# A change to a kernel

A Trainium2 kernel in Tile for eight cores. Each change is traced through the code before it is run; then its result is given, and at the end why.

## The inputs

From the reference program:

~~~python
D_MODEL = 1024
BATCH = 1
SEQ = 1024
DEPTH = 1
CHUNK = 64
RET_HEADS = 4
RET_QK_DIM = 256
RET_V_DIM = 256
RET_QK = RET_HEADS * RET_QK_DIM
RET_V = RET_HEADS * RET_V_DIM
POOL_WINDOWS = (2, 4, 8, 16)
POOL_GROUPS = 4
POOL_GROUP_DIM = 256
POOL_WIDTH = POOL_GROUPS * POOL_GROUP_DIM
N_BRANCH = 2
IN_WIDTH = 2 * RET_QK + 2 * RET_V + POOL_WIDTH + N_BRANCH * D_MODEL
D_FF = 2816
ROPE_BASE = 10000.0
NORM_EPS = 1e-6
FFN_RES_WEIGHT = 0.5
kernel_name = "hybrid_retention_pool_macaron"
_drawn_inputs = setup_float32
def setup_float32(seed: int = 0) -> dict:
    key = jax.random.key(0)
    ks = jax.random.split(key, 20)
    f32 = jnp.float32
    def nrm(k, shape, fan_in):
        return jax.random.normal(k, shape, f32) * (fan_in ** -0.5)
    def gain(k, shape):
        return 1.0 + 0.02 * jax.random.normal(k, shape, f32)
    return {
        "x": jax.random.normal(ks[0], (BATCH, SEQ, D_MODEL), f32),
        "norm_ffn1": gain(ks[1], (DEPTH, D_MODEL)),
        "ffn1_w_in": nrm(ks[2], (DEPTH, D_MODEL, 2 * D_FF), D_MODEL),
        "ffn1_w_out": nrm(ks[3], (DEPTH, D_FF, D_MODEL), D_FF),
        "norm_mix": gain(ks[4], (DEPTH, D_MODEL)),
        "w_in": nrm(ks[5], (DEPTH, D_MODEL, IN_WIDTH), D_MODEL),
        "gate_bias": 0.02 * jax.random.normal(ks[6], (DEPTH, N_BRANCH, D_MODEL), f32),
        "pool_w": nrm(ks[7], (DEPTH, POOL_GROUPS, POOL_GROUP_DIM, POOL_GROUP_DIM), POOL_GROUP_DIM),
        "pool_scale": gain(ks[8], (DEPTH, POOL_WIDTH)),
        "w_ret_up": nrm(ks[9], (DEPTH, RET_V, D_MODEL), RET_V),
        "w_pool_up": nrm(ks[10], (DEPTH, POOL_WIDTH, D_MODEL), POOL_WIDTH),
        "w_out": nrm(ks[11], (DEPTH, D_MODEL, D_MODEL), D_MODEL),
        "norm_ffn2": gain(ks[12], (DEPTH, D_MODEL)),
        "ffn2_w_in": nrm(ks[13], (DEPTH, D_MODEL, 2 * D_FF), D_MODEL),
        "ffn2_w_out": nrm(ks[14], (DEPTH, D_FF, D_MODEL), D_FF),
        "norm_final": gain(ks[15], (D_MODEL,)),
    }
def setup_float32(seed=0):
    import zlib
    import numpy as np
    out = dict(_drawn_inputs(seed))
    spreads = {}
    factors = {'norm_ffn1': 5.562,
     'norm_mix': 3.919,
     'gate_bias': 8.0,
     'pool_scale': 20.9,
     'norm_ffn2': 21.38,
     'norm_final': 8.187}
    for name, (base, spread) in spreads.items():
        noise = np.random.default_rng([zlib.crc32(name.encode()), seed]).standard_normal(out[name].shape)
        drawn = base * np.exp(spread * noise) if base else spread * noise
        out[name] = __import__('jax').numpy.asarray(drawn.astype(out[name].dtype))
    for name, factor in factors.items():
        out[name] = (out[name] * factor).astype(out[name].dtype)
    return out
def setup_inputs():
    return {k: jnp.asarray(v).astype(jnp.bfloat16) for k, v in setup_float32(0).items()}
~~~

## The kernel

This version passes the check below. Parts that the changes do not touch are left out, as marked.

~~~python
import math
import ml_dtypes
import numpy as np
from concourse import bass, mybir
from concourse.libnrt import PhysicalAddress, logical_to_physical_core_id
from concourse.replica_groups import get_dma_mask_from_physical
BF = mybir.dt.bfloat16
F32 = mybir.dt.float32
ACT = mybir.ActivationFunctionType
ALU = mybir.AluOpType
ENG = mybir.EngineType
D = 1024
T = 256
P = 128
FF = 2816
FH = FF // 2
NJ = FH // P
KD = D // P
EPS = 1e-6
GROUPS = [list(range(8))]
W1_GROUPS = ((0, 1), (2, 3), (4, 5), (6, 7), (8, 9, 10))
def input_shard_spec():
    return {
        "x": (None, ("core_a", "core_b"), None),
        "ffn1_w_out": (None, "hbm", None),
        "ffn2_w_out": (None, "hbm", None),
        "gate_bias": (None, None, "hbm"),
        "pool_w": (None, "hbm", None, None),
        "pool_scale": (None, "hbm"),
        "w_ret_up": (None, None, "hbm"),
        "w_pool_up": (None, None, "hbm"),
        "w_out": (None, "hbm", None),
    }
# ... lines 34 to 67 left out
            def band(j_pos, i_pos):
                ig = 256 * t + i_pos
                cnt = np.minimum(ig + 1.0, float(win))
                v = np.where((j_pos <= i_pos) & (j_pos > i_pos - win), 1.0 / cnt, 0.0)
                return v - (j_pos == i_pos)
# ... lines 73 to 78 left out
def kernel(tc, ins, outs):
# ... lines 80 to 86 left out
    V, S, PE, G = nc.vector, nc.scalar, nc.tensor, nc.gpsimd
    with (
        tc.tile_pool(name="wts", bufs=1) as wp,
        tc.tile_pool(name="cst", bufs=1) as cp,
        tc.tile_pool(name="per", bufs=1) as pp,
        tc.tile_pool(name="wrk", bufs=2) as kp,
        tc.tile_pool(name="ps", bufs=1, space=bass.MemoryType.PSUM) as psp,
        tc.tile_pool(name="dr", bufs=1, space=bass.MemoryType.DRAM) as dp,
        tc.manual_schedule(engines={ENG.PE, ENG.SP, ENG.Activation, ENG.DVE, ENG.Pool}),
    ):
        def acc():
            return psp.tile([P, 512], F32, name="acc", tag="acc", bufs=6)
        def trp():
            return psp.tile([P, 8, P], BF, name="trp", tag="trp", bufs=2)
# ... lines 101 to 106 left out
        ):
            rx[nm] = pp.tile(shape, BF, name="rx_" + nm)
        rx["fin0"] = dp.tile([3, P, 2, 512], BF, name="rx_fin0")
        rx["near"] = pp.tile([P, 3, 258], F32, name="rx_near")
        rx["far"] = pp.tile([P, 4, 258], F32, name="rx_far")
        xin = pp.tile([P, 2, D], BF, name="xin", tag="xth")
        xsrc = ins["x"][0].rearrange("(b p) d -> p b d", p=P)
        nc.sync.dma_start(out=xin[:, 0], in_=xsrc[:, 0])
        pid_sp = nc.sync.partition_id()
        wsp = nc.sync.snap(pid_sp % 2)
        ident = cp.tile([P, P], BF, name="ident")
        vec0 = cp.tile([8, P], BF, name="vec0")
        vec = cp.tile([40, P], BF, name="vec")
        vrow = lambda nm, pat, **k: ins[nm][:].rearrange(pat, **k)
        S.dma_start(out=vec0[:], in_=vrow("norm_ffn1", "o (c p) -> (o c) p", p=P))
        S.dma_start(out=xin[:, 1], in_=xsrc[:, 1])
        ones = cp.tile([P, P], BF, name="ones")
        V.memset(ones[:], 1.0)
        G.affine_select(
            out=ident[:], in_=ones[:], pattern=[[-1, P]], compare_op=ALU.is_equal, fill=0.0,
            base=0, channel_multiplier=1,
        )
        V.memset(vec[0:8], 0.0)
        marker = cp.tile([1, 2], F32, name="marker")
        def mark():
            return G.memset(marker[:], 0.0)
        def after(load, trigger):
            tc.add_manual_dep(
                load.ins, trigger.ins.name,
                mybir.DependencyInfo(mybir.DependencyClass.Sync, mybir.DependencyReason.DATA),
                reason="the exchange goes first",
            )
        w1g = {}
        w2t = []
        def load_w1(name, gi, tag, halves=(0, 1), split=(1, 1)):
            src = ins[name][0].rearrange("(c p) f -> p c f", p=P)
            js = W1_GROUPS[gi]
            n = len(js) * P
            if halves[0] == 0:
                w1g[gi] = wp.tile([P, 2, KD, n], BF, name=f"w1_{gi}", tag=tag)
            t = w1g[gi]
            dmas = []
            for half in halves:
                off = wsp * FH + (half * FF + js[0] * P)
                step = KD // split[half]
                for k in range(0, KD, step):
                    dmas.append(nc.sync.dma_start(
                        out=t[:, half, k:k + step], in_=src[:, k:k + step, bass.ds(off, n)]
                    ))
            return dmas[0]
        def load_ffn_out(name, parts=((0, 0, 6), (1, 0, 5))):
            src = ins[name][0].rearrange("(c p) d -> p c d", p=P)
            dmas = []
            for gi, a, b in parts:
                if a == 0:
                    w2t[gi:gi + 1] = [wp.tile([P, (6, 5)[gi], D], BF, name=f"w2_{gi}", tag=f"w2_{gi}")]
                for n, off in enumerate((wsp * (-512) + 512, wsp * 512)):
                    dmas.append(nc.sync.dma_start(
                        out=w2t[gi][:, a:b, n * 512:(n + 1) * 512],
                        in_=src[:, gi * 6 + a:gi * 6 + b, bass.ds(off, 512)],
                    ))
            return dmas[0]
        wsec = {}
        wis = ins["w_in"][0].rearrange("(c p) (s e) -> p c s e", p=P, e=512)
        def load_sec(nm, sec, tag, split=1):
            wsec[nm] = wp.tile([P, KD, 512], BF, name="ws_" + nm, tag=tag)
            step = KD // split
            return [nc.sync.dma_start(
                out=wsec[nm][:, k:k + step].unsqueeze(2), in_=wis[:, k:k + step, bass.ds(wsp + sec, 1), :]
            ) for k in range(0, KD, step)][0]
        wup = {}
        def load_up(nm, key, tag):
            t = wp.tile([P, 2, 4, 512], BF, name="wu_" + nm, tag=tag)
            src = ins[key][0].rearrange("(h c p) e -> p h c e", h=2, p=P)
            dma = nc.sync.dma_start(out=t[:, 0:1], in_=src[:, bass.ds(wsp, 1)])
            nc.sync.dma_start(out=t[:, 1:2], in_=src[:, bass.ds(wsp * (-1) + 1, 1)])
            wup[nm] = t
            return dma
        for gi in range(5):
            load_w1("ffn1_w_in", gi, f"A{gi}", split=((2, 2), (2, 1))[gi] if gi < 2 else (1, 1))
        w2s = ins["ffn1_w_out"][0].rearrange("(c p) d -> p c d", p=P)
        for gi in range(2):
            w2t.append(wp.tile([P, (6, 5)[gi], D], BF, name=f"w2_{gi}", tag=f"w2_{gi}"))
        for n in range(2):
            cs = slice(n * 512, (n + 1) * 512)
            for a, b in ((0, 6), (6, 11)) if n == 0 else ((0, 6), (6, 9), (9, 11)):
                gi = a // 6
                nc.sync.dma_start(out=w2t[gi][:, a - gi * 6:b - gi * 6, cs], in_=w2s[:, a:b, cs])
        load_sec("v", 4, "Bv")
        nc.sync.dma_start(out=vec[8:16], in_=vrow("norm_mix", "o (c p) -> (o c) p", p=P))
        nc.sync.dma_start(out=vec[16:24], in_=vrow("norm_ffn2", "o (c p) -> (o c) p", p=P))
        nc.sync.dma_start(out=vec[24:32], in_=vrow("gate_bias", "o b (c p) -> (o b c) p", p=P))
        nc.sync.dma_start(out=vec[32:36], in_=vrow("pool_scale", "o (c p) -> (o c) p", p=P))
        tabs = cp.tile([P, 2, 2, 2, T], BF, name="tabs")
        masks = cp.tile([P, 2, 384], BF, name="masks")
        pb = cp.tile([P, 2, 400], BF, name="pb")
        coef = cp.tile([P, 8], F32, name="coef")
        def load_tables(pairs):
            dmas = []
            for dst, src in pairs:
                letters = " ".join("abcdefg"[: len(dst.shape)])
                dmas.append(nc.sync.dma_start(
                    out=dst,
                    in_=src[bass.ds(pid_sp, 1)].rearrange(f"o {letters} -> (o a) {letters[2:]}"),
                ))
            return dmas[0]
        gfin = cp.tile([P, D], BF, name="gfin")
        negh = cp.tile([P, 4], F32, name="negh")
        V.memset(negh[:], -0.5)
        inv256 = cp.tile([P, 1], BF, name="inv256")
        warm = cp.tile([P, 512], BF, name="warm")
        V.memset(warm[:], 0.0)
        V.memset(inv256[:], 1.0 / 256.0)
        V.memset(rx["near"][:], 0.0)
        V.memset(rx["far"][:], 0.0)
        S.activation(cp.tile([1, 1], BF, name="tabl")[:], warm[0:1, 0:1], ACT.Silu)
        NSEM = 12
        with tc.collective(
            replica_groups=GROUPS,
            shared_outs=[t[:] for t in rx.values()],
            sems=NSEM,
        ) as cc:
            sems = list(cc.sems)
            nxt = [0]
            def route(arm, dst_logical):
                ph = logical_to_physical_core_id(dst_logical, arm.node_id_4)
                pa = PhysicalAddress.from_phys(ph)
                return pa, get_dma_mask_from_physical(arm.pa.phys, ph)
            def take_sem():
                nxt[0] += 1
                return sems[nxt[0] - 1]
            ring = [take_sem() for _ in range(4)]
            turn = [0]
            def pair_send(dst, src):
                sem = ring[turn[0] % 4]
                turn[0] += 1
                for arm in tc.SwitchCoreId([ENG.Pool], n=128):
                    pa, mask = route(arm, arm.logical ^ 1)
                    cc.remote_dma(
                        dst, src, remote_sem=sem, pid=pa.pnc, routing_id=pa.rid,
                        dma_engine_mask=mask,
                    )
                return lambda: cc.wait_inc(sem, 16, acquire=[dst], expected_ns=0)
            gT = cp.tile([P, 40], F32, name="gT")
            hbias = cp.tile([P, 8], F32, name="hbias")
            def new_ss():
                return kp.tile([P, 4], F32, name="ss", tag="ss", bufs=4)
            def square(h, n, ss):
                junk = kp.tile([P, 512], BF, name="junk", tag="b16", bufs=4)
                S.activation(
                    junk[:], h[:, n * 512:(n + 1) * 512], ACT.Square,
                    scale=1.0 / 32.0, accum_out=ss[:, n:n + 1],
                )
            def square_v(src, init, dst):
                junk = kp.tile([P, 512], BF, name="junk", tag="b16", bufs=4)
                n = src.shape[1]
                V.tensor_tensor_reduce(
                    junk[:, 0:n], src, src, 1.0 / 1024.0, init, ALU.mult, ALU.add, dst
                )
            def inv_pow(ss):
                G.tensor_tensor(ss[:, 3:4], ss[:, 2:3], negh[:, 0:1], ALU.pow)
            def scale(h, ss, nv=640):
                un = kp.tile([P, D], BF, name="un", tag="un", bufs=1)
                V.tensor_scalar(un[:, 0:nv], h[:, 0:nv], ss[:, 3:4], None, ALU.mult)
                S.activation(un[:, nv:D], h[:, nv:D], ACT.Copy, scale=ss[:, 3:4])
                return un
            def norm_T(un, b, goff, uT, nact=3):
                bs = slice(b * P, (b + 1) * P)
                for q in range(2):
                    pt = trp()
                    for c in range(4):
                        PE.transpose(pt[:, c, :], un[:, (q * 4 + c) * P:(q * 4 + c + 1) * P], ident[:])
                    if q == 0:
                        V.tensor_tensor(
                            uT[:, 0:4, bs], pt[:, 0:4, :],
                            gT[:, goff:goff + 4].unsqueeze(2).to_broadcast([P, 4, P]), ALU.mult,
                        )
                    else:
                        for c in range(nact):
                            S.activation(uT[:, 4 + c, bs], pt[:, c, :], ACT.Copy,
                                         scale=gT[:, goff + 4 + c:goff + 5 + c])
                        for c in range(nact, 4):
                            V.tensor_scalar(uT[:, 4 + c, bs], pt[:, c, :], gT[:, goff + 4 + c:goff + 5 + c],
                                            None, ALU.mult)
            def ffn_half(ps, uT, j, half, t0, n, ks=range(KD), off=0, first=True):
                gi = next(i for i, g in enumerate(W1_GROUPS) if j in g)
                jo = (j - W1_GROUPS[gi][0]) * P
                for k in ks:
                    PE.matmul(
                        ps[:, half * 256 + off:half * 256 + off + n],
                        lhsT=w1g[gi][:, half, k, jo:jo + P],
                        rhs=uT[:, k, t0:t0 + n],
                        start=first and k == 0, stop=k == KD - 1,
                    )
            def ffn_gate(ps, t0, n, rb):
                sg = kp.tile([P, 256], BF, name="sg", tag="sg", bufs=2)
                if rb is None:
                    S.activation(sg[:, 0:n], ps[:, 0:n], ACT.Silu)
                else:
                    gs = kp.tile([P, 256], F32, name="gs", tag="f32t", bufs=3)
                    V.tensor_tensor(gs[:, 0:n], ps[:, 0:n], rb[:, t0:t0 + n], ALU.mult)
                    S.activation(sg[:, 0:n], gs[:, 0:n], ACT.Silu)
                return sg
            def ffn_act(ps, sg, actT, j, t0, n):
                V.tensor_tensor(actT[:, j, t0:t0 + n], sg[:, 0:n], ps[:, 256:256 + n], ALU.mult)
            def ffn_in(uT, actT, js, t0, n, rb=None):
                late = []
                for j in js:
                    ps = acc()
                    for half in range(2):
                        ffn_half(ps, uT, j, half, t0, n)
                    late.append((ps, ffn_gate(ps, t0, n, rb), actT, j, t0, n))
                    if rb is None or len(late) > 1:
                        ffn_act(*late.pop(0))
                for args in late:
                    ffn_act(*args)
            def out_mm(lhs, rhs, nk, b, n, ps=None, ks=None):
                bs = slice(b * P, (b + 1) * P)
                ns = slice(n * 512, (n + 1) * 512)
                ps = ps or acc()
                for k in ks or range(nk):
                    PE.matmul(ps[:], lhsT=lhs[:, k, bs], rhs=rhs(k, ns), start=k == 0, stop=k == nk - 1)
                return ps
            def out_evac(ps, n, b, res, hl, sb, whole=False, r=None, late=None):
                ns = slice(n * 512, (n + 1) * 512)
                if r is None:
                    S.copy(sb[:, ns], ps[:])
                else:
                    S.activation(sb[:, ns], ps[:], ACT.Copy, scale=r[:, 3:4])
                half = 0.5 if r is None else r[:, 0:1]
                def add():
                    V.scalar_tensor_tensor(hl[:, ns], ps[:], half, res[:, ns], ALU.mult, ALU.add)
                if late is None:
                    add()
                else:
                    late.append(add)
                if not whole:
                    return pair_send(rx[f"f1_{b}"][:, ns], sb[:, ns])
                if n == 1:
                    return pair_send(rx[f"f1_{b}"][:], sb[:])
            def combine_a(hl, b, ss):
                for n in range(2):
                    ns = slice(n * 512, (n + 1) * 512)
                    V.scalar_tensor_tensor(hl[:, ns], rx[f"f1_{b}"][:, ns], 0.5, hl[:, ns], ALU.mult, ALU.add)
                    square(hl, n, ss)
            def combine(hl, b, n, ss):
                ns = slice(n * 512, (n + 1) * 512)
                V.scalar_tensor_tensor(hl[:, ns], rx[f"f1_{b}"][:, ns], 0.5, hl[:, ns], ALU.mult, ALU.add)
                if n == 0:
                    square(hl, 0, ss)
                else:
                    V.tensor_scalar(ss[:, 1:2], ss[:, 0:1], EPS, None, ALU.add)
                    square_v(hl[:, ns], ss[:, 1:2], ss[:, 2:3])
                    inv_pow(ss)
            def sendbuf():
                return kp.tile([P, D], BF, name="sb", tag="sb", bufs=2)
            w2k = lambda k, ns: w2t[0][:, k, ns] if k < 6 else w2t[1][:, k - 6, ns]
            wps = acc()
            def warm_up(n):
                for i in range(n):
                    PE.matmul(wps[:], lhsT=warm[:, 0:P], rhs=warm[:], start=True, stop=True)
            warm_up(4)
            xss = [cp.tile([P, 4], F32, name=f"xss{b}") for b in range(2)]
            uT1 = pp.tile([P, KD, T], BF, name="uT1", tag="uT", bufs=2)
            def x_T(b, mid=None):
                pts = []
                for cs in ((0, 1, 2), (3, 4, 5), (6, 7)):
                    pt = acc()[:].rearrange("p (a b) -> p a b", a=4)
                    for i, c in enumerate(cs):
                        PE.matmul(pt[:, i, :], lhsT=xin[:, b, c * P:(c + 1) * P], rhs=ident[:], start=True, stop=True)
                    pts.append(pt)
                    if mid:
                        mid()
                        mid = None
                return pts
            def x_evac(b, pts):
                bs = slice(b * P, (b + 1) * P)
                def evac(pt, i, c, n):
                    V.tensor_tensor(
                        uT1[:, c:c + n, bs], pt[:, i:i + n, :],
                        gT[:, c:c + n].unsqueeze(2).to_broadcast([P, n, P]), ALU.mult,
                    )
                evac(pts[0], 0, 0, 1)
                evac(pts[0], 1, 1, 2)
                for i in range(3):
                    S.activation(uT1[:, 3 + i, bs], pts[1][:, i, :], ACT.Copy, scale=gT[:, 3 + i:4 + i])
                evac(pts[2], 0, 6, 2)
            def gain_T():
                vt = trp()
                PE.transpose(vt[:, 0, 0:8], vec0[:], ident[0:8, 0:8])
                V.tensor_copy(gT[:, 0:8], vt[:, 0, 0:8])
# ... lines 398 to 406 left out
            for b in range(2):
                dg = kp.tile([P, 512], BF, name="dg", tag="b16", bufs=4)[:, 0:P]
                V.tensor_scalar(dg, ident[:], xss[b][:, 3:4], None, ALU.mult)
                dgs.append(dg)
            actT = pp.tile([P, NJ, T], BF, name="actT1", tag="actT", bufs=1)
# ... lines 412 to 423 left out
            rb = pp.tile([P, T], F32, name="rb", tag="tb1")
# ... lines 425 to 443 left out
            h1 = [pp.tile([P, D], F32, name=f"h1_{b}", tag=f"h{b}", bufs=1) for b in range(2)]
            uT2 = pp.tile([P, KD, T], BF, name="uT2", tag="uT", bufs=2)
            qT = pp.tile([P, 4, T], BF, name="qT")
            kT = pp.tile([P, 4, T], BF, name="kT", tag="ta")
            vtok = [pp.tile([P, 512], BF, name=f"vtok{b}") for b in range(2)]
            ptok = [pp.tile([P, 512], BF, name=f"ptok{b}") for b in range(2)]
# ... lines 450 to 465 left out
            combine(h1[0], 0, 1, ss)
            un = scale(h1[0], ss)
            sb = sendbuf()
            late = []
            arrive[0] = out_evac(out_mm(actT, w2k, NJ, 1, 0), 0, 1, xin[:, 1], h1[1], sb, r=xss[1], late=late)
            ps = out_mm(actT, w2k, NJ, 1, 1, ks=range(0, 6))
            norm_T(un, 0, 8, uT2)
            late[0]()
            arrive[1] = out_evac(out_mm(actT, w2k, NJ, 1, 1, ps=ps, ks=range(6, NJ)), 1, 1, xin[:, 1], h1[1], sb, r=xss[1])
# ... lines 475 to 478 left out
            poolw = pp.tile([P, 4, T], BF, name="poolw", tag="xth")
# ... lines 480 to 485 left out
            def rope_mm(nm, b, ps=None, cs=range(4)):
                bs = slice(b * P, (b + 1) * P)
                ps = ps or acc()
                for c in cs:
                    for k in range(KD):
                        PE.matmul(
                            ps[:, c * P:(c + 1) * P], lhsT=wsec[nm][:, k, c * P:(c + 1) * P],
                            rhs=uT2[:, k, bs], start=k == 0, stop=k == KD - 1,
                        )
                return ps
            def rope(ps, which, dst, b):
                bs = slice(b * P, (b + 1) * P)
                pv = ps[:].rearrange("p (h f t) -> p h f t", h=2, f=2)
                A = kp.tile([P, 2, 2, P], F32, name="ropeA", tag="f32t", bufs=3)
                B = kp.tile([P, 2, 2, P], F32, name="ropeB", tag="f32t", bufs=3)
                cb = tabs[:, which, 0, :, bs].unsqueeze(2).to_broadcast([P, 2, 2, P])
                sbn = tabs[:, which, 1, :, bs].unsqueeze(2).to_broadcast([P, 2, 2, P])
                V.tensor_tensor(A[:], pv, cb, ALU.mult)
                V.tensor_tensor(B[:], pv, sbn, ALU.mult)
                dv = dst[:, :, bs].rearrange("p (h f) t -> p h f t", f=2)
                V.tensor_tensor(dv[:, :, 0], A[:, :, 0], B[:, :, 1], ALU.subtract)
                V.tensor_tensor(dv[:, :, 1], A[:, :, 1], B[:, :, 0], ALU.add)
            def tok_mm(nm, b, ps=None, ks=range(KD)):
                bs = slice(b * P, (b + 1) * P)
                ps = ps or acc()
                for k in ks:
                    PE.matmul(ps[:], lhsT=uT2[:, k, bs], rhs=wsec[nm][:, k, :], start=k == 0, stop=k == KD - 1)
                return ps
            ktok = []
            def k_tok(b):
                pt = trp()
                for c in range(4):
                    PE.transpose(pt[:, c, :], kT[:, c, b * P:(b + 1) * P], ident[:])
                kt = pp.tile([P, 4, P], BF, name=f"ktok{b}")
                V.tensor_copy(kt[:], pt[:, 0:4, :])
                ktok.append(kt)
# ... lines 522 to 525 left out
            psp0 = tok_mm("p", 0)
            un = scale(h1[1], ss)
            S.copy(ptok[0][:], psp0[:])
            psk = rope_mm("k", 0, cs=range(2))
            norm_T(un, 1, 8, uT2, 4)
            rope_mm("k", 0, psk, cs=(2, 3))
            rope(psk, 1, kT, 0)
# ... lines 533 to 535 left out
            k_tok(1)
            st_sem, ph_sem = take_sem(), take_sem()
            S.copy(ptok[1][:], tok_mm("p", 1)[:])
            for arm in tc.SwitchCoreId([ENG.Pool], n=128):
# ... lines 540 to 545 left out
            sts = pp.tile([P, 2, 2, T], BF, name="sts", tag="tb0")
# ... lines 547 to 579 left out
            ssum = pp.tile([P, 2, 2, T], BF, name="ssum", tag="tb1")
            def prefix_a(h):
                hs = slice(h * 512, (h + 1) * 512)
                stf = kp.tile([P, 512], F32, name="stf", tag="f32t", bufs=3)
                S.activation(stf[:], rx["st0"][:, hs], ACT.Copy, scale=coef[:, h:h + 1])
                return stf
            def prefix(h, stf):
                hs = slice(h * 512, (h + 1) * 512)
                V.scalar_tensor_tensor(stf[:], rx["st1"][:, hs], coef[:, 2 + h:3 + h], stf[:], ALU.mult, ALU.add)
                V.scalar_tensor_tensor(
                    ssum[:, h].rearrange("p a b -> p (a b)"), rx["st2"][:, hs], coef[:, 4 + h:5 + h], stf[:],
                    ALU.mult, ALU.add,
                )
            rope(rope_mm("q", 0), 0, qT, 0)
            rope(rope_mm("q", 1), 0, qT, 1)
            sgT = pp.tile([P, 4, T], BF, name="sgT")
            def sec_g(c2):
                ps = acc()
                for ci in range(2):
                    c = c2 * 2 + ci
                    for k in range(KD):
                        PE.matmul(
                            ps[:, ci * T:(ci + 1) * T], lhsT=wsec["g"][:, k, c * P:(c + 1) * P],
                            rhs=uT2[:, k, :], start=k == 0, stop=k == KD - 1,
                        )
                S.activation(sgT[:, c2 * 2:c2 * 2 + 2, :].rearrange("p a b -> p (a b)"), ps[:], ACT.Silu)
# ... lines 606 to 609 left out
            for g in range(2):
# ... lines 611 to 617 left out
                pd = kp.tile([P, 2, T], BF, name="pooled", tag="b16", bufs=4)
                S.copy(pd[:].rearrange("p a b -> p (a b)"), ps[:])
                pooled.append(pd)
            th = pp.tile([P, 4, 2, T], BF, name="th", tag="xth")
            def gates(cs, b, ps=None, brs=(0, 1)):
# ... lines 623 to 633 left out
                for ci, c in enumerate(cs):
                    for br in brs:
                        o = (ci * 2 + br) * P
                        S.activation(
                            th[:, c, br, bs], ps[:, o:o + P], ACT.Tanh,
                            bias=hbias[:, br * 4 + c:br * 4 + c + 1], scale=0.5,
                        )
            sc = []
            for h in range(2):
# ... lines 643 to 649 left out
                s = pp.tile([P, 384], BF, name=f"sc{h}")
# ... lines 651 to 654 left out
            poolT = pp.tile([P, 4, T], BF, name="poolT")
# ... lines 656 to 666 left out
            wo = wp.tile([P, 4, D], BF, name="wo", tag="A4")
# ... lines 668 to 672 left out
            retT = pp.tile([P, 4, T], BF, name="retT")
            gates((0,), 0)
            sqs, rgs = [], []
            for h in range(2):
                ps = acc()
                for e in range(2):
                    es = slice(h * T + e * P, h * T + (e + 1) * P)
                    o = e * T
                    PE.matmul(ps[:, o:o + T], lhsT=vtok[0][:, es], rhs=sc[h][:, 0:256], start=True, stop=False)
                    PE.matmul(ps[:, o + P:o + T], lhsT=vtok[1][:, es], rhs=sc[h][:, 256:384], start=False, stop=False)
                    for dc in range(2):
                        PE.matmul(ps[:, o:o + T], lhsT=ssum[:, h, dc, e * P:(e + 1) * P],
                                  rhs=qT[:, h * 2 + dc, :], start=False, stop=dc == 1)
                sq = kp.tile([P, 512], BF, name="sq", tag="b16", bufs=4)
                S.activation(sq[:], ps[:], ACT.Square)
                rg = kp.tile([P, 2, T], F32, name="rg", tag="f32t", bufs=3)
                V.tensor_tensor(
                    rg[:], ps[:].rearrange("p (a b) -> p a b", a=2), sgT[:, h * 2:h * 2 + 2, :], ALU.mult
                )
                sqs.append(sq)
                rgs.append(rg)
            gates((1,), 0)
            p2 = trp()[:].rearrange("p a b -> p (a b)").bitcast(F32)
            for h in range(2):
                for b in range(2):
                    for e in range(2):
                        PE.matmul(p2[:, h * 2 + b:h * 2 + b + 1], lhsT=sqs[h][:, e * T + b * P:e * T + (b + 1) * P],
                                  rhs=inv256[:], start=e == 0, stop=e == 1)
            rss = kp.tile([P, 8], F32, name="rss", bufs=1)
            V.tensor_scalar(rss[:, 0:4], p2[:, 0:4], EPS, None, ALU.add)
            G.tensor_tensor(rss[:, 4:8], rss[:, 0:4], negh[:], ALU.pow)
            diag = kp.tile([P, 4, P], BF, name="diag", tag="b16", bufs=4)
            for c in range(4):
                V.tensor_scalar(diag[:, c, :], ident[:], rss[:, 4 + c:5 + c], None, ALU.mult)
            gates((2, 3), 0)
            gates((0,), 1)
            rb = acc()
            PE.matmul(rb[:], lhsT=ones[:], rhs=diag[:].rearrange("p a b -> p (a b)"), start=True, stop=True)
            for h in range(2):
                V.tensor_tensor(
                    retT[:, h * 2:h * 2 + 2, :], rgs[h][:],
                    rb[:, h * T:(h + 1) * T].unsqueeze(1).to_broadcast([P, 2, T]), ALU.mult,
                )
            wait = pair_send(rx["rt"][:], retT[:])
            mT = pp.tile([P, 4, T], BF, name="mT", tag="ta")
            h2 = h1
            def up(ps, ci, c2, b, br, nm, loc, ks):
                bs = slice(b * P, (b + 1) * P)
                c = c2 * 2 + ci
                o = ci * 256 + br * P
                for k in ks:
                    src = loc if k < 4 else rx[nm]
                    PE.matmul(
                        ps[:, o:o + P], lhsT=wup[nm][:, k // 4, k % 4, c * P:(c + 1) * P],
                        rhs=src[:, k % 4, bs], start=k == 0, stop=k == 7,
                    )
            def rt_part(b, c2, ci, ks):
                up(ups[b, c2], ci, c2, b, 0, "rt", retT, ks)
            def merge(ps, c2, b):
                bs = slice(b * P, (b + 1) * P)
                mt = kp.tile([P, 2, 2, P], BF, name="mt", tag="b16", bufs=4)
                V.scalar_tensor_tensor(
                    mt[:], th[:, c2 * 2:c2 * 2 + 2, :, bs], 1.0,
                    ps[:].rearrange("p (a b t) -> p a b t", a=2, b=2), ALU.add, ALU.mult,
                )
                V.tensor_tensor(mT[:, c2 * 2:c2 * 2 + 2, bs], mt[:, :, 0], mt[:, :, 1], ALU.add)
            def merge_one(ps, c, b):
                bs, o = slice(b * P, (b + 1) * P), (c % 2) * 256
                mt = kp.tile([P, 4, P], BF, name="mt1", tag="b16", bufs=4)[:, 0:2]
                V.scalar_tensor_tensor(
                    mt, th[:, c, :, bs], 1.0, ps[:, o:o + 256].rearrange("p (b t) -> p b t", b=2),
                    ALU.add, ALU.mult,
                )
                V.tensor_tensor(mT[:, c, bs], mt[:, 0], mt[:, 1], ALU.add)
            w1g.clear()
            w1_tags = ["Bk", "Bv", "Bp", "Bq", "Bg"]
            after(load_w1("ffn2_w_in", 0, w1_tags[0]), mark())
            load_w1("ffn2_w_in", 1, w1_tags[1])
            wait()
            ups = {}
            def pl_part(b, parts=((0, 0), (0, 1), (1, 0), (1, 1))):
                for c2, ci in parts:
                    if ci == 0 or (b, c2) == (1, 1):
                        ups[b, c2] = acc()
                        ups[b, c2, ci] = ups[b, c2]
                    up(ups[b, c2], ci, c2, b, 1, "pl", poolT, range(8))
            gates((1,), 1)
            pl_part(0)
            for c2 in range(2):
                rt_part(0, c2, 0, range(4))
            gates((2,), 1)
            for c2 in range(2):
                rt_part(0, c2, 0, range(4, 8))
                rt_part(0, c2, 1, range(8))
                merge(ups[0, c2], c2, 0)
            pl_part(1, ((0, 0),))
            wok = lambda k, ns: wo[:, k, ns]
            sb = sendbuf()
            pss = [out_mm(mT, wok, 4, 0, n, ks=(0, 1)) for n in range(2)]
            for n in range(2):
                out_mm(mT, wok, 4, 0, n, ps=pss[n], ks=(2, 3))
                wait = out_evac(pss[n], n, 0, h1[0], h2[0], sb, True)
            after(load_w1("ffn2_w_in", 2, w1_tags[2]), mark())
            load_w1("ffn2_w_in", 3, w1_tags[3])
            load_w1("ffn2_w_in", 4, w1_tags[4], (0,))
            load_ffn_out("ffn2_w_out", ((1, 4, 5),))
            wait()
            pl_part(1, ((0, 1), (1, 0), (1, 1)))
            ss = new_ss()
            combine_a(h2[0], 0, ss)
            for ci in range(2):
                rt_part(1, 0, ci, range(8))
            merge(ups[1, 0], 0, 1)
            G.tensor_scalar(ss[:, 0:1], ss[:, 0:1], EPS, None, ALU.add)
            G.tensor_tensor(ss[:, 2:3], ss[:, 0:1], ss[:, 1:2], ALU.add)
            inv_pow(ss)
            gates((3,), 1)
            up(ups[1, 1, 0], 0, 1, 1, 0, "rt", retT, range(8))
            merge_one(ups[1, 1, 0], 2, 1)
            up(ups[1, 1, 1], 1, 1, 1, 0, "rt", retT, range(8))
            un = scale(h2[0], ss, 384)
            merge_one(ups[1, 1, 1], 3, 1)
            pss = [out_mm(mT, wok, 4, 1, n, ks=(0, 1)) for n in range(2)]
            uT3 = pp.tile([P, KD, T], BF, name="uT3", tag="uT", bufs=2)
            norm_T(un, 0, 16, uT3)
            sb = sendbuf()
            for n in range(2):
                out_mm(mT, wok, 4, 1, n, ps=pss[n], ks=(2, 3))
                wait = out_evac(pss[n], n, 1, h1[1], h2[1], sb, True)
            after(load_w1("ffn2_w_in", 4, w1_tags[4], (1,)), mark())
            load_ffn_out("ffn2_w_out", ((0, 0, 6),))
            for n, off in enumerate((wsp * (-512) + 512, wsp * 512)):
                nc.sync.dma_start(
                    out=gfin[:, n * 512:(n + 1) * 512],
                    in_=ins["norm_final"][bass.ds(off, 512)].partition_broadcast(P),
                )
            wait()
            actT2 = pp.tile([P, NJ, T], BF, name="actT2", tag="actT", bufs=1)
            ffn_in(uT3, actT2, range(0, 2), 0, P)
            ss = new_ss()
            for n in range(2):
                combine(h2[1], 1, n, ss)
            ffn_in(uT3, actT2, range(2, 4), 0, P)
            un = scale(h2[1], ss)
            ffn_in(uT3, actT2, range(4, 9), 0, P)
            norm_T(un, 1, 16, uT3)
            h3 = [pp.tile([P, D], F32, name="h3_0", tag="xth"), pp.tile([P, 512], F32, name="h3_1", tag="ta")]
            V.tensor_copy(h3[0][:, 0:512], h2[0][:, bass.ds(wv * (-512) + 512, 512)])
            V.tensor_copy(h3[0][:, 512:1024], h2[0][:, bass.ds(wv * 512, 512)])
            V.tensor_copy(h3[1][:], h2[1][:, bass.ds(wv * 512, 512)])
            ffn_in(uT3, actT2, range(9, NJ), 0, P)
            fin = pp.tile([P, 2, 512], BF, name="fin", tag="tb0")
            ov = out[0].rearrange("(t b p) d -> b p t d", p=P, b=2)
            ob = out[0].rearrange("(t b p) d -> b t p d", p=P, b=2)
            def fin_send(src, dst, acq):
                sem = take_sem()
                for arm in tc.SwitchCoreId([ENG.Pool], n=128):
                    base, r = arm.logical - arm.logical % 8, arm.logical % 8
                    if r >= 2:
                        pa, mask = route(arm, base)
                        cc.remote_dma(
                            dst((r >> 1) - 1, r & 1), src, remote_sem=sem, pid=pa.pnc,
                            routing_id=pa.rid, dma_engine_mask=mask,
                        )
                    elif r == 0:
                        cc.wait_inc(sem, arrivals(arm, base, range(2, 8)), acquire=[acq])
            def arrivals(arm, base, senders):
                n = 0
                for c in senders:
                    sp = logical_to_physical_core_id(base + c, arm.node_id_4)
                    n += bin(get_dma_mask_from_physical(sp, arm.pa.phys)).count("1")
                return n
            def final_piece(b, c0, n, hg, sq):
                cs = slice(c0, c0 + n)
                V.scalar_tensor_tensor(h3[b][:, cs], rx[f"f1_{b}"][:, cs], 0.5, h3[b][:, cs], ALU.mult, ALU.add)
                sq(h3[b][:, cs])
                V.tensor_tensor(hg[:, c0 % 512:c0 % 512 + n], h3[b][:, cs], gfin[:, cs], ALU.mult)
            def sq_act(dst):
                def f(src):
                    n = src.shape[1]
                    junk = kp.tile([P, 512], BF, name="junk", tag="b16", bufs=4)
                    S.activation(junk[:, 0:n], src, ACT.Square, scale=1.0 / 32.0, accum_out=dst)
                return f
            def final_mm(b, c0, n):
                ps = acc()
                for k in range(NJ):
                    PE.matmul(ps[:, 0:n], lhsT=actT2[:, k, b * P:(b + 1) * P], rhs=w2k(k, slice(c0, c0 + n)),
                              start=k == 0, stop=k == NJ - 1)
                return ps
            def final_out(b, c0, n, sb, keep=True):
                cs = slice(c0, c0 + n)
                ps = final_mm(b, c0, n)
                S.copy(sb[:, cs], ps[:, 0:n])
                if keep:
                    V.scalar_tensor_tensor(h3[b][:, cs], ps[:, 0:n], 0.5, h3[b][:, cs], ALU.mult, ALU.add)
                c1 = (c0 + 512) % 1024
                wait = pair_send(rx[f"f1_{b}"][:, c1:c1 + n], sb[:, cs])
                sent = mark()
                wait()
                return sent
            def new_hg():
                return [kp.tile([P, 512], F32, name="hg", tag="f32t", bufs=3) for n in range(2)]
            sb = sendbuf()
            for n in range(2):
                final_out(0, n * 512, 512, sb)
            ffn_in(uT3, actT2, range(0, 4), P, P)
            ss, hg = new_ss(), new_hg()
            final_piece(0, 512, 512, hg[1], lambda h: square_v(h, EPS, ss[:, 0:1]))
            final_piece(0, 0, 512, hg[0], lambda h: square_v(h, ss[:, 0:1], ss[:, 2:3]))
            inv_pow(ss)
            V.tensor_scalar(fin[:, 0], hg[0][:], ss[:, 3:4], None, ALU.mult)
            S.activation(fin[:, 1], hg[1][:], ACT.Copy, scale=ss[:, 3:4])
            fin_send(fin[:, 1, :], lambda t, w: rx["fin0"][t, :, w, :], rx["fin0"][:])
            after(nc.sync.dma_start(out=ov[0, :, 0, 0:512], in_=fin[:, 1]), mark())
            nc.sync.dma_start(out=ov[0, :, 0, 512:1024], in_=fin[:, 0])
            with tc.If(pid_sp < 1):
                nc.sync.dma_start(out=ob[0, 1], in_=rx["fin0"][0].rearrange("p a c -> p (a c)"))
            ffn_in(uT3, actT2, range(4, NJ), P, P)
            S.activation(marker[:, 1:2], negh[0:1, 0:1], ACT.Sqrt, scale=-1.0)
            finu = pp.tile([P, 258], F32, name="finu", tag="tb1")
            fss = (finu[:, 0:1], finu[:, 257:258])
            fbf = finu[:, 1:257].bitcast(BF)
            near, far, read = [take_sem() for _ in range(3)], take_sem(), take_sem()
            def own_send(part):
                cs = ((slice(65, 193)), slice(0, 65), slice(193, 258))[part]
                last = part == 2
                for arm in tc.SwitchCoreId([ENG.Pool], n=128):
                    base, r = arm.logical - arm.logical % 8, arm.logical % 8
                    if r >= 1:
                        pa, mask = route(arm, base)
                        dst = rx["near"][:, r - 1, cs] if r < 4 else rx["far"][:, r - 4, cs]
                        cc.remote_dma(
                            dst, finu[:, cs], remote_sem=near[last * min(r, 2)] if r < 4 else far, pid=pa.pnc,
                            routing_id=pa.rid, dma_engine_mask=mask, local_sem=read,
                        )
                    elif part == 1:
                        cc.wait_inc(near[0], 2 * arrivals(arm, base, range(1, 4)), acquire=[rx["near"][:, :, 0:193]])
                    elif part == 2:
                        for i, c in enumerate((range(1, 2), range(2, 4))):
                            cc.wait_inc(near[1 + i], arrivals(arm, base, c),
                                        acquire=[rx["near"][:, c[0] - 1:c[-1], 193:258]])
            sb = sendbuf()
            for c0, n in ((0, 384), (384, 128)):
                sent = final_out(1, c0, n, sb, keep=False)
            for t in (1, 2):
                with tc.If(pid_sp < 1):
                    after(
                        nc.sync.dma_start(out=ob[0, 1 + t], in_=rx["fin0"][t].rearrange("p a c -> p (a c)")), sent
                    )
            h3o = h3[1]
            rxo = rx["f1_1"]
            sx = kp.tile([P, 16], F32, name="sx", bufs=1)
            def own(a, b, src, whole):
                V.scalar_tensor_tensor(h3o[:, a:b], src, 0.5, h3o[:, a:b], ALU.mult, ALU.add)
                if whole is not None:
                    sq_act(whole)(h3o[:, a:b])
                    V.tensor_tensor(fbf[:, a:b], h3o[:, a:b], gfin[:, 512 + a:512 + b], ALU.mult)
            def add(a, b, src):
                V.scalar_tensor_tensor(h3o[:, a:b], src, 0.5, h3o[:, a:b], ALU.mult, ALU.add)
            def gain(a, b):
                V.tensor_tensor(fbf[:, a:b], h3o[:, a:b], gfin[:, 512 + a:512 + b], ALU.mult)
            psa = final_mm(1, 640, 256)
            add(0, 384, rxo[:, 512:896])
            add(384, 512, rxo[:, 896:1024])
            add(128, 384, psa[:, 0:256])
            psb = final_mm(1, 512, 128)
            psc = final_mm(1, 896, 128)
            gain(128, 384)
            own_send(0)
            add(0, 128, psb[:, 0:128])
            sq_act(fss[0])(h3o[:, 0:384])
            gain(0, 128)
            own_send(1)
            add(384, 512, psc[:, 0:128])
            sq_act(fss[1])(h3o[:, 384:512])
            gain(384, 512)
            own_send(2)
            ot = wp.tile([P, 4, D], BF, name="ot", tag="A0")
            def norm_out(t, w, src, eng, a=0, b=512):
                dst = ot[:, t, w * 512 + a:w * 512 + b]
                src = src[:, a:b]
                if eng is V:
                    V.tensor_scalar(dst, src, sx[:, 12 + t:13 + t], None, ALU.mult)
                else:
                    S.activation(dst, src, ACT.Copy, scale=sx[:, 12 + t:13 + t])
            n32 = rx["near"]
            V.scalar_tensor_tensor(sx[:, 0:1], fss[0], EPS, fss[1], ALU.add, ALU.add)
            V.tensor_tensor(sx[:, 0:1], sx[:, 0:1], n32[:, 0, 0:1], ALU.add)
            V.scalar_tensor_tensor(sx[:, 1:2], n32[:, 1, 0:1], EPS, n32[:, 2, 0:1], ALU.add, ALU.add)
            S.activation(sx[:, 8:9], n32[:, 0, 257:258], ACT.Sqrt, bias=sx[:, 0:1])
            V.reciprocal(sx[:, 12:13], sx[:, 8:9])
            V.scalar_tensor_tensor(
                sx[:, 9:10], n32[:, 1, 257:258], sx[:, 1:2], n32[:, 2, 257:258], ALU.add, ALU.add
            )
            S.activation(sx[:, 9:10], sx[:, 9:10], ACT.Sqrt)
            for arm in tc.SwitchCoreId([ENG.Pool], n=128):
                base, r = arm.logical - arm.logical % 8, arm.logical % 8
                if r == 0:
                    cc.wait_inc(far, 3 * arrivals(arm, base, range(4, 8)), acquire=[rx["far"][:]])
                else:
                    pa, mask = route(arm, base)
                    cc.wait_inc(
                        read, 3 * bin(mask).count("1"), acquire_for_writing=[finu[:]], block_collective=True,
                    )
            f32 = rx["far"]
            pair = sx[:, 4:8].rearrange("p (t w) -> p t w", w=2)
            norm_out(0, 0, fbf, V)
            V.tensor_tensor(sx[:, 4:8], f32[:, :, 0], f32[:, :, 257], ALU.add)
            norm_out(0, 1, rx["near"][:, 0, 1:257].bitcast(BF), V)
            V.scalar_tensor_tensor(sx[:, 10:12], pair[:, :, 0], EPS, pair[:, :, 1], ALU.add, ALU.add)
            S.activation(sx[:, 10:12], sx[:, 10:12], ACT.Sqrt)
            V.reciprocal(sx[:, 13:14], sx[:, 9:10])
            nb = [rx["near"][:, i, 1:257].bitcast(BF) for i in range(3)]
            fb = [rx["far"][:, i, 1:257].bitcast(BF) for i in range(4)]
            norm_out(1, 0, nb[1], V)
            norm_out(1, 1, nb[2], S, 0, 256)
            norm_out(1, 1, nb[2], V, 256, 512)
            V.reciprocal(sx[:, 14:16], sx[:, 10:12])
            norm_out(2, 0, fb[0], S, 0, 256)
            norm_out(2, 1, fb[1], V)
            norm_out(2, 0, fb[0], V, 256, 512)
            norm_out(3, 1, fb[3], S, 0, 256)
            norm_out(3, 0, fb[2], V)
            norm_out(3, 1, fb[3], V, 256, 512)
            with tc.If(pid_sp < 1):
                nc.sync.dma_start(out=ov[1, :, 0, 0:512], in_=ot[:, 0, 0:512])
                nc.sync.dma_start(out=ov[1, :, 0, 512:1024], in_=ot[:, 0, 512:1024])
                nc.sync.dma_start(out=ov[1, :, 1, 0:512], in_=ot[:, 1, 0:512])
                nc.sync.dma_start(out=ov[1, :, 1, 512:1024], in_=ot[:, 1, 512:1024])
                nc.sync.dma_start(out=ov[1, :, 2], in_=ot[:, 2])
                nc.sync.dma_start(out=ov[1, :, 3], in_=ot[:, 3])
~~~

## The check

Each version is built for the chip and then run in the instruction-level simulator with its race detector on. The run must end, and the outputs must be finite and agree with the reference within bounds. A version can fail by a data race, a semaphore race, a deadlock, NaN or inf, wrong values, a read of memory that it has not written, or a refusal by the build. The simulator fills memory that was never written with NaN and refuses most reads of bytes that still belong to an earlier tile. Tile gives a tile its slot at its first write; tiles of one tag take their slots in the order in which the code first writes them, while other ready work may be reordered; a deadlock over slots is found when the kernel is built.

## Change 1, to the kernel above

~~~diff
--- before.py
+++ after.py
@@ -220,7 +220,7 @@
         V.memset(rx["near"][:], 0.0)
         V.memset(rx["far"][:], 0.0)
         S.activation(cp.tile([1, 1], BF, name="tabl")[:], warm[0:1, 0:1], ACT.Silu)
-        NSEM = 12
+        NSEM = 10
         with tc.collective(
             replica_groups=GROUPS,
             shared_outs=[t[:] for t in rx.values()],
@@ -235,10 +235,10 @@
             def take_sem():
                 nxt[0] += 1
                 return sems[nxt[0] - 1]
-            ring = [take_sem() for _ in range(4)]
+            ring = [take_sem() for _ in range(2)]
             turn = [0]
             def pair_send(dst, src):
-                sem = ring[turn[0] % 4]
+                sem = ring[turn[0] % 2]
                 turn[0] += 1
                 for arm in tc.SwitchCoreId([ENG.Pool], n=128):
                     pa, mask = route(arm, arm.logical ^ 1)
@@ -790,7 +790,7 @@
             up(ups[1, 1, 0], 0, 1, 1, 0, "rt", retT, range(8))
             merge_one(ups[1, 1, 0], 2, 1)
             up(ups[1, 1, 1], 1, 1, 1, 0, "rt", retT, range(8))
-            un = scale(h2[0], ss, 384)
+            un = scale(h2[0], ss, 512)
             merge_one(ups[1, 1, 1], 3, 1)
             pss = [out_mm(mT, wok, 4, 1, n, ks=(0, 1)) for n in range(2)]
             uT3 = pp.tile([P, KD, T], BF, name="uT3", tag="uT", bufs=2)
~~~

### Trace

1. The diff, hunk by hunk.
   - `NSEM = 12` becomes 10: the number of semaphores the collective reserves.
   - `ring` has two semaphores instead of four, and `pair_send` indexes `turn[0] % 2`. This touches the remote semaphore of every pair exchange (printed: `rx["f1_0"]`, `rx["f1_1"]`, `rx["rt"]`) and each `cc.wait_inc(sem, 16, ...)`.
   - `scale(h2[0], ss, 384)` becomes 512: the split of `un` between VectorE and ScalarE. Tag `un` and its shape stay the same.

2. Are ten semaphores enough? Printed takers: ring 2, `st_sem` and `ph_sem` 2, `fin_send` once 1, `near` 3, `far` 1, `read` 1. The sum is 10. The old sum was 12 with a ring of 4, equal to the old NSEM, so the left-out lines take none. The last take is `sems[9]`, which is in range.

3. Does the split at 512 leave a gap? VectorE writes `un[:, 0:512]` from `h[:, 0:512]`; ScalarE writes `un[:, 512:1024]` with `scale=ss[:, 3:4]`. Together they cover 1024 columns. The source is fp32 SBUF, the output bf16 SBUF, and the scalar is [P, 1] fp32 written by `inv_pow(ss)`. `norm_T(un, 0, 16, uT3)` reads all eight chunks. Both halves have a writer, so this closes.

4. What does the ring now carry? Number the sends on one core's Pool. Block 0 of the first FFN gives sends 0 and 1; block 1 gives sends 2 and 3, stored by `arrive[0] = out_evac(...)` and `arrive[1] = out_evac(...)`. The old slots were 0, 1, 2, 3. The new slots are 0, 1, 0, 1. Each send raises the peer's semaphore for that slot, and each wait asks for 16 more on it.

5. Are strictly alternating exchanges safe with two slots? In `final_out` the order is send t, `mark()`, `wait()`. The peer issues t+2 after its wait for this core's t+1. This core issues t+1 only after its own wait t, on the same Pool queue. So the peer's t+2 follows this core's wait t. The same holds for the printed `rt` exchange and the two whole-row sends (`wait = out_evac(..., True)`, then `wait()`). These places close.

6. Are exchanges with two in flight also safe? In the block 1 lines, send 2 is followed by `ps = out_mm(...)`, `norm_T`, `late[0]()` and then send 3, with no `arrive[0]()` between. Two sends are outstanding there. Block 0's sends and waits are in left-out lines 450 to 465 or just before. The assignment into existing slots `arrive[0]` and `arrive[1]` shows the same two-entry form, and `combine(h1[0], 0, 1, ss)` needs exchange 1 received before send 2.

7. Follow that order with cores A and B: send 0, send 1, wait 0, wait 1, send 2, send 3. B may issue send 2 once its waits 0 and 1 are met. Those waits prove only that A's sends 0 and 1 landed. A issued both before its own wait 0, so nothing B has seen shows that A passed wait 0, nor that B's own send 0 fully landed at A.

8. What can then happen on A's slot 0? Its first wait wants 16. Suppose B's send 0 has delivered 12 increments and is delayed on its other engines. B's send 2 may add 4, and A's wait 0 passes with part of `rx["f1_0"]` not landed. The Trainium skill, in its DMA page, warns of this: engines finish independently, and two DMAs in flight sharing one semaphore can satisfy a wait before the earlier one has landed. Issue order on Pool gives no completion order, so the queue does not close the question.

9. Did four slots prevent it? Send 4 would be the first reuse of slot 0. B issues it after its wait 3, met by A's send 3, which A issues after its waits 0 and 1. So wait 0 precedes the reuse. With two slots, send 2 is the reuse, and that chain is missing. Correction to step 6: block 0's exact wait placement is not printed. If wait 0 stood before send 1, exchange 0 would be ordered.

10. Does another exchange order block 1's pair against the next use of slot 0? The state exchange and the `pl` exchange lie in left-out lines, so this remains open. Between sends 1 and 2 the printed lines contain only local work on VectorE, TensorE and ScalarE, with no handshake back to the peer.

11. Weighing: the semaphore count and the `un` split hold. The reuse of slot 0 by send 2 while the peer's wait 0 may be unmet is the earliest fault, and it is an ordering fault on every schedule even when the values come out right. Stale values would be a later, timing-dependent effect. No circular wait arises, since increments are only added early. The forecast is that the race detector reports a semaphore race in the first FFN's pair exchange. The doubt is the left-out placement of block 0's waits.

Verdict before the run: it fails with a semaphore race (chance of passing: 14 in 100).

### Result

The version failed with a semaphore race.

~~~text
concourse.bass_interp.WorkerRaceCondition: Worker process crashed during simulation: 3 (exit code 1), 4 (exit code 1), 5 (exit code 1), 6 (exit code 1)
Worker 3 raised bass_rust.SemaphoreRace: core 3 (I-917) increments semaphore 101:collective_0_88 from 16 to 32 and is ordered neither after DVE (I-10960)'s wait for it >= 16 nor after core 3 (I-542) (incremented it to 16), which that wait counted: on hardware it may land first and be what that wait saw instead.
(The other workers' errors are in this exception's `raised`, and on stderr.)
~~~

## Why change 1 failed

Another version passed the same check. Against the failing version:

~~~diff
--- before.py
+++ after.py
@@ -220,7 +220,7 @@
         V.memset(rx["near"][:], 0.0)
         V.memset(rx["far"][:], 0.0)
         S.activation(cp.tile([1, 1], BF, name="tabl")[:], warm[0:1, 0:1], ACT.Silu)
-        NSEM = 10
+        NSEM = 12
         with tc.collective(
             replica_groups=GROUPS,
             shared_outs=[t[:] for t in rx.values()],
@@ -235,10 +235,10 @@
             def take_sem():
                 nxt[0] += 1
                 return sems[nxt[0] - 1]
-            ring = [take_sem() for _ in range(2)]
+            ring = [take_sem() for _ in range(4)]
             turn = [0]
             def pair_send(dst, src):
-                sem = ring[turn[0] % 2]
+                sem = ring[turn[0] % 4]
                 turn[0] += 1
                 for arm in tc.SwitchCoreId([ENG.Pool], n=128):
                     pa, mask = route(arm, arm.logical ^ 1)
@@ -985,9 +985,9 @@
             nb = [rx["near"][:, i, 1:257].bitcast(BF) for i in range(3)]
             fb = [rx["far"][:, i, 1:257].bitcast(BF) for i in range(4)]
             norm_out(1, 0, nb[1], V)
+            V.reciprocal(sx[:, 14:16], sx[:, 10:12])
             norm_out(1, 1, nb[2], S, 0, 256)
             norm_out(1, 1, nb[2], V, 256, 512)
-            V.reciprocal(sx[:, 14:16], sx[:, 10:12])
             norm_out(2, 0, fb[0], S, 0, 256)
             norm_out(2, 1, fb[1], V)
             norm_out(2, 0, fb[0], V, 256, 512)
~~~

The edit `ring = [take_sem() for _ in range(2)]` with `turn[0] % 2` gives every second pair exchange the same semaphore. Each send adds 16 at the peer. The message shows that reuse: core 3's I-917 raises `collective_0_88` from 16 to 32, while a DVE read waits for 16, which I-542 supplied. The likely pair is send 0 and send 2; the message does not name them.

`pair_send`'s `cc.wait_inc` executes nothing. A reader of `rx["f1_0"]` waits, here `combine`. The sender reaches send 2 after reading its own exchanges 0 and 1: `scale(h1[0], ss)` precedes the `out_evac` activation on ScalarE. That proves the peer's sends landed, but not that the peer's reader passed 16 or that send 0 landed there. The deciding rule, from the message, is that an increment must be ordered after the earlier wait or after the increment that wait counted.

`range(4)` and `% 4` move the reuse to send 4, curing this missing order; `NSEM = 12` supplies the slots. The Trainium skill's DMA page warns that two DMAs in flight on one semaphore can fill a count early, and the message agrees. On a chip no printed line or run shows send 0 still landing when send 2 arrives, after the intervening matmuls, so on this evidence only the checker objects.

The trace in hindsight. The forecast was right. Step 7 decided it, with step 9's comparison; step 7's "A issued both before its own wait 0" rested on left-out lines. Step 5 is false: "only after its own wait t, on the same Pool queue". `pair_send`'s `wait_inc` holds no engine, and both block 0 `final_out` sends precede the first `final_piece` read, so two are in flight there too; with two slots that is likely a second fault (not run). With four slots those two and the next two sends use distinct slots. Step 10 is false: "only local work on VectorE, TensorE and ScalarE"; `inv_pow` runs on GpSimd and `combine` reads the peer's data. Step 9's "after its wait 3" rested on left-out lines. Step 9's "If wait 0 stood before send 1, exchange 0 would be ordered" is false as well, and so is the doubt in step 11 that rests on it: the place of `pair_send`'s `wait_inc` orders no send, while a read of exchange 0 ordered before send 1 would give that chain. Step 2's count of 10 is right.

To carry over. When a ring of remote semaphores is shortened, check for each reuse that the new send comes, through real data or engine order, after the peer's data reader of the earlier exchange or after the increments that this reader's wait counted, since a `wait_inc` declared as in `pair_send` orders no later send by itself.
